# A change to a kernel

A Trainium2 kernel in Tile. Each change is traced through the code before it is run; then its result is given, and at the end why.

## The inputs

From the reference program:

~~~python
D_MODEL = 1024
BATCH = 1
SEQ = 1024
DEPTH = 1
HGRN_EXPAND = 128
HGRN_WIDTH = D_MODEL
HGRN_HEADS = HGRN_WIDTH // HGRN_EXPAND
HGRN_HEAD_V = HGRN_WIDTH // HGRN_HEADS
HGRN_CHUNK = 16
POOL_WINDOWS = (2, 4, 8, 16)
POOL_GROUPS = len(POOL_WINDOWS)
POOL_WIDTH = D_MODEL
POOL_GROUP_DIM = POOL_WIDTH // POOL_GROUPS
D_FF = 4 * D_MODEL
IN_COLS = 4 * HGRN_WIDTH + POOL_WIDTH + 2 * D_MODEL
DEEPNORM_ALPHA = (2.0 * DEPTH) ** 0.25
DEEPNORM_BETA = (8.0 * DEPTH) ** -0.25
LN_EPS = 1e-5
RMS_EPS = 1e-6
kernel_name = "hgrn2_multiscale_pool_gated_hybrid_deepnorm"
_drawn_inputs = setup_inputs
def setup_inputs(seed: int = 0) -> dict:
    key = jax.random.key(seed)
    ks = jax.random.split(key, 15)
    f32 = jnp.float32
    nrm = lambda k, s: jax.random.normal(k, s, f32)
    return {
        "x": nrm(ks[0], (BATCH, SEQ, D_MODEL)),
        "w_in": nrm(ks[1], (DEPTH, D_MODEL, IN_COLS)) * D_MODEL ** -0.5,
        "lb_logits": nrm(ks[2], (DEPTH + 1, HGRN_WIDTH)) * 0.5,
        "hgrn_norm_g": 1.0 + 0.05 * nrm(ks[3], (DEPTH, HGRN_WIDTH)),
        "w_a": nrm(ks[4], (DEPTH, HGRN_WIDTH, D_MODEL)) * HGRN_WIDTH ** -0.5,
        "w_pool": nrm(ks[5], (DEPTH, POOL_GROUPS, POOL_GROUP_DIM, POOL_GROUP_DIM)) * POOL_GROUP_DIM ** -0.5,
        "pool_scale": 1.0 + 0.05 * nrm(ks[6], (DEPTH, POOL_WIDTH)),
        "w_out": nrm(ks[7], (DEPTH, D_MODEL, D_MODEL)) * (D_MODEL ** -0.5) * DEEPNORM_BETA,
        "ln1_g": 1.0 + 0.05 * nrm(ks[8], (DEPTH, D_MODEL)),
        "ln1_b": 0.02 * nrm(ks[9], (DEPTH, D_MODEL)),
        "w_up": nrm(ks[10], (DEPTH, D_MODEL, D_FF)) * D_MODEL ** -0.5,
        "w_down": nrm(ks[11], (DEPTH, D_FF, D_MODEL)) * (D_FF ** -0.5) * DEEPNORM_BETA,
        "ln2_g": 1.0 + 0.05 * nrm(ks[12], (DEPTH, D_MODEL)),
        "ln2_b": 0.02 * nrm(ks[13], (DEPTH, D_MODEL)),
    }
def setup_inputs(seed=0):
    import zlib
    import numpy as np
    out = dict(_drawn_inputs(seed))
    spreads = {}
    factors = {'lb_logits': 6.24, 'hgrn_norm_g': 8.0, 'pool_scale': 4.593, 'ln1_b': 2.727, 'ln2_b': 2.755}
    for name, (base, spread) in spreads.items():
        noise = np.random.default_rng([zlib.crc32(name.encode()), seed]).standard_normal(out[name].shape)
        drawn = base * np.exp(spread * noise) if base else spread * noise
        out[name] = __import__('jax').numpy.asarray(drawn.astype(out[name].dtype))
    for name, factor in factors.items():
        out[name] = (out[name] * factor).astype(out[name].dtype)
    return out
~~~

## The kernel

This version passes the check below.

~~~python
import math
from contextlib import ExitStack, nullcontext
import concourse.bass as bass
import concourse.tile as tile
from concourse import mybir
from concourse.masks import make_identity
from concourse._compat import with_exitstack
F32 = mybir.dt.float32
F32R = mybir.dt.float32r
U32 = mybir.dt.uint32
AF = mybir.ActivationFunctionType
ALU = mybir.AluOpType
_TC = dict(schedule_with_timeline_sim=True)
P = 128
S = 1024
D = 1024
FF = 4096
KT = D // P
HEADS = 8
HALF = 512
CH = HALF // P
SUB = 16
NB = HALF // SUB
HALO = 16
LINE = 16
NW = 10
PRIO_LAST = 3000
QUARTER = HALF // 2
PRIO = 60
WINDOWS = (2, 4, 8, 16)
ALPHA = 2.0 ** 0.25
LN_EPS = 1e-5
RMS_EPS = 1e-6
QSCALE = float(P) ** -0.5
PSUM = bass.MemoryType.PSUM
@with_exitstack
def tile_hybrid_block(
    ctx: ExitStack,
    tc: tile.TileContext,
    x: bass.AP,
    w_in: bass.AP,
    lb_logits: bass.AP,
    hgrn_norm_g: bass.AP,
    w_a: bass.AP,
    w_pool: bass.AP,
    pool_scale: bass.AP,
    w_out: bass.AP,
    ln1_g: bass.AP,
    ln1_b: bass.AP,
    w_up: bass.AP,
    w_down: bass.AP,
    ln2_g: bass.AP,
    ln2_b: bass.AP,
    out: bass.AP,
):
    nc = tc.nc
    V, A, G, PE = nc.vector, nc.scalar, nc.gpsimd, nc.tensor
    x2, out2 = x[0], out[0]
    w_in, w_a, w_out, w_up, w_down, w_pool = (
        t[0] for t in (w_in, w_a, w_out, w_up, w_down, w_pool)
    )
    const = ctx.enter_context(tc.tile_pool(name="const", bufs=1))
    pp = ctx.enter_context(tc.tile_pool(name="pp", bufs=4, space=PSUM))
    hd = ctx.enter_context(tc.tile_pool(name="hd", bufs=1, space=bass.MemoryType.DRAM))
    stat = ctx.enter_context(tc.tile_pool(name="stat", bufs=1))
    pad = ctx.enter_context(tc.tile_pool(name="pad", bufs=1, side="right"))
    G.memset(pad.tile([P, 24], F32, name="pad_top"), 0.0)
    rows_scope, w_scope = ExitStack(), ExitStack()
    act = ctx.enter_context(tc.tile_pool(name="act", bufs=28))
    seq = [0]
    def nm(s):
        seq[0] += 1
        return f"{s}_{seq[0]}"
    def act_tile():
        return act.tile([P, 2, HALF], F32R, tag="act", name=nm("act"))
    def ps_tile(tag="pj", bufs=4):
        return pp.tile([P, HALF], F32, tag=tag, name=nm("ps_" + tag), bufs=bufs)
    def f(t):
        return t.bitcast(F32)
    def mm3(ps, terms):
        n = len(terms)
        for i, (wh, wl, xh, xl) in enumerate(terms):
            PE.matmul(ps, wh, xh, start=i == 0, stop=False)
            PE.matmul(ps, wh, xl, start=False, stop=False)
            PE.matmul(ps, wl, xh, start=False, stop=i == n - 1)
    def split_act(src):
        t = act_tile()
        hi, lo = t[:, 0], t[:, 1]
        A.copy(hi, src)
        V.tensor_sub(lo, src, f(hi))
        return hi, lo
    def split(src, tile_of):
        hi, lo = tile_of(), tile_of()
        A.copy(hi, src)
        V.tensor_sub(lo, src, f(hi))
        return hi, lo
    def split_into(t, src):
        A.copy(t[:, 0], src)
        V.tensor_sub(t[:, 1], src, f(t[:, 0]))
    ident = const.tile([P, P], F32, name="ident")
    make_identity(nc, ident)
    cmask = const.tile([P, P], F32, name="cmask")
    G.memset(cmask, 1.0)
    G.affine_select(
        out=cmask, in_=cmask, compare_op=ALU.is_ge, fill=0.0, base=0,
        pattern=[[1, P]], channel_multiplier=-1,
    )
    eps_rms = const.tile([P, 1], F32, name="eps_rms")
    G.memset(eps_rms, RMS_EPS)
    eps_ln = const.tile([P, 1], F32, name="eps_ln")
    G.memset(eps_ln, LN_EPS)
    inv_n = const.tile([P, HALO], F32, name="inv_n")
    for i in range(HALO):
        G.memset(inv_n[:, i : i + 1], 1.0 / (i + 1))
    r = [None] * 8
    xp = {name: [None] * CH for name in ("a11", "a12", "a22", "s1", "s2", "s3", "s4")}
    def transposed_parts(tiles, off, name, kp, tag):
        ps = ps_tile(tag, 2)
        for c in range(CH):
            PE.transpose(ps[:, c * P : (c + 1) * P], tiles[c][:, off + kp * P : off + (kp + 1) * P], ident)
        xp[name][kp] = act_tile()
        split_into(xp[name][kp], ps)
    s3_rows = [None] * CH
    def row_sums(t):
        a11, a12 = r[t - CH][:, :HALF], r[t - CH][:, HALF:]
        a21, a22 = r[t][:, :HALF], r[t][:, HALF:]
        s1, s3 = s1_rows[t - CH], s3_rows[t - CH]
        if s3 is None:
            V.tensor_add(s1, a21, a22)
            s3_rows[t - CH] = a21
            V.tensor_sub(a21, a11, a21)
            yield
        else:
            V.tensor_sub(s3, a11, a21)
            yield
            V.tensor_add(s1, a21, a22)
        V.tensor_sub(a11, s1, a11)
        yield
        V.tensor_sub(a12, a12, a11)
        yield
    def first_tokens(*names):
        for name in names:
            for kp in range(CH):
                transposed_parts(r[:CH], HALF if name == "a12" else 0, name, kp, "tr")
    def second_tokens(name, *tags):
        where = dict(s2=(r[:CH], 0), s3=(s3_rows, 0), s1=(s1_rows, 0), a22=(r[CH:], HALF), s4=(r[:CH], HALF))
        tiles, off = where[name]
        for kp in range(CH):
            transposed_parts(tiles, off, name, kp, tags[kp % len(tags)])
    def prod(ps, w, name, first):
        wh, wl = w
        for k in range(CH):
            th, tl = xp[name][k][:, 0], xp[name][k][:, 1]
            PE.matmul(ps, wh[:, k], th, start=first and k == 0, stop=False, skip_group_check=True)
            PE.matmul(ps, wh[:, k], tl, start=False, stop=False, skip_group_check=True)
            PE.matmul(ps, wl[:, k], th, start=False, stop=k == CH - 1, skip_group_check=True)
    def raw_tile():
        return wq.tile([P, CH, 2, P], F32, tag="raw", name=nm("raw"), bufs=2)
    def w_blocks(src, c1, c2, tile_of=raw_tile):
        raw = tile_of(), tile_of()
        def load(*which):
            for kh in range(2):
                rows_of = src[kh * HALF : (kh + 1) * HALF, :].rearrange("(k p) c -> p k c", p=P)
                if c2 == c1 + P and len(which) == 2:
                    done = nc.sync.dma_start(
                        out=raw[kh].rearrange("p k n c -> p k (n c)"), in_=rows_of[:, :, c1 : c1 + 2 * P]
                    )
                else:
                    for n in which:
                        c = (c1, c2)[n]
                        done = nc.sync.dma_start(out=raw[kh][:, :, n], in_=rows_of[:, :, c : c + P])
            return done
        return raw, load
    def loaded_blocks(*args):
        raw, load = w_blocks(*args)
        load(0, 1)
        return raw
    def w_tile():
        return wq.tile([P, CH, P], F32R, tag="w", name=nm("w"), bufs=NW)
    def w_part(src):
        return split(src, w_tile)
    def w_diff(a, b):
        t = wq.tile([P, CH, P], F32, tag="t", name=nm("t"), bufs=2)
        V.tensor_sub(t, a, b)
        return t
    n_c = [0]
    def c_wide():
        n_c[0] += 1
        pool, n = (wq, 2) if n_c[0] % 3 == 0 else (ca, 4)
        return pool.tile([P, HALF + 2 * HALO], F32, tag="c", name=nm("c"), bufs=n)[:, : HALO + HALF]
    spare = []
    def c_tile():
        return spare.pop() if spare else c_wide()[:, HALO:]
    def pair(raw, rooms, takes, pz_tag="pj", twin=False):
        b11, b12, b21, b22 = (raw[kh][:, :, n] for kh in range(2) for n in range(2))
        c, ps = {}, {}
        def copied(room, ps):
            t = room()
            A.copy(t, ps)
            return t
        def added(t, ps):
            V.tensor_add(t, t, ps)
            return t
        def t3():
            c["t"] = w_diff(b22, b12)
            return w_part(c["t"])
        def t2():
            V.tensor_add(c["t"], c["t"], b11)
            return w_part(c["t"])
        def t4():
            V.tensor_sub(c["t"], b21, c["t"])
            return w_part(c["t"])
        def t1():
            return w_part(w_diff(b12, b11))
        def p1(w):
            ps["a"] = ps_tile()
            prod(ps["a"], w, "a11", True)
            c[11] = copied(rooms[0], ps["a"])
        def p2(w):
            ps["c"] = ps_tile()
            prod(ps["c"], w, "a12", True)
        def p7(w):
            ps["z"] = ps_tile(pz_tag, 4 if pz_tag == "pj" else 2)
            prod(ps["z"], w, "s3", True)
            with tc.high_priority(PRIO):
                takes[0](added(c[11], ps["c"]))
                c[22] = copied(rooms[2], ps["z"])
        def p6(w):
            prod(ps["a"], w, "s2", False)
            with tc.high_priority(PRIO):
                c[21] = copied(rooms[1], ps["a"])
        def p4(w):
            prod(ps["z"], w, "a22", False)
            with tc.high_priority(PRIO):
                takes[2](added(c[21], ps["z"]))
        def p5(w):
            prod(ps["a"], w, "s1", False)
            with tc.high_priority(PRIO):
                takes[3](added(c[22], ps["a"]))
        def p3(w):
            prod(ps["a"], w, "s4", False)
            with tc.high_priority(PRIO):
                takes[1](ps["a"])
        def t0():
            return w_part(b11)
        def b_21():
            return w_part(b21)
        def b_22():
            return w_part(b22)
        return (
            ((t0,), ((t0, p1),)),
            ((b_21,), ((b_21, p2),)),
            *((((t3,), ((t3, p7),)), ((t2,), ((t2, p6),))) if twin else (((t3, t2), ((t2, p6), (t3, p7))),)),
            ((t4, t1) if twin else (t1, t4), ((t1, p5), (t4, p4))),
            ((b_22,), ((b_22, p3),)),
        )
    def run(*pairs, made=()):
        for i, steps in enumerate(zip(*pairs)):
            made_now = list(made[i]) if made else []
            if made_now:
                made_now.pop(0)()
            ws = [{operand: operand() for operand in operands} for operands, _ in steps]
            for n in range(len(ws[0])):
                if made_now:
                    made_now.pop(0)()
                for w, (_, products) in zip(ws, steps):
                    operand, product = products[n]
                    product(w[operand])
    def run_second(pairs, sums):
        def later(name, *tags, summed=False):
            def made():
                if summed:
                    for one in sums:
                        next(one)
                second_tokens(name, *tags)
            return made
        made = (
            (later("s3", "tr", "hg", summed=True), later("s2", "tr", summed=True)), (later("s1", "tr"),),
            (later("a22", "tr"), later("s4", "tr", summed=True)), (),
        )
        run(*(p[2:] for p in pairs), made=made)
    ca = ctx.enter_context(tc.tile_pool(name="ca", bufs=4, reuse_waits="tile"))
    s1_rows = [None] * CH
    wq = w_scope.enter_context(tc.tile_pool(name="wq", bufs=1, side="right", reuse_waits="tile"))
    with tc.tile_pool(name="xr", bufs=8, side="right", reuse_waits="tile") as xr:
        prm_r = xr.tile([32, P], F32, tag="prm", name="prm_r", bufs=1)
        nc.scalar.dma_start(out=prm_r[0:16, :], in_=lb_logits.rearrange("l (j p) -> (l j) p", p=P))
        nc.scalar.dma_start(out=prm_r[16:24, :], in_=hgrn_norm_g[0].rearrange("(j p) -> j p", p=P))
        nc.scalar.dma_start(out=prm_r[24:32, :], in_=pool_scale[0].rearrange("(j p) -> j p", p=P))
        prm = const.tile([P, 32], F32, name="prm")
        ps = ps_tile("tr", 2)
        PE.transpose(ps[:, 0:32], prm_r, ident[0:32, 0:32])
        V.tensor_copy(prm, ps[:, 0:32])
        g_col, pscale = prm[:, 16:24], prm[:, 24:32]
        lb = const.tile([P, 8], F32, name="lb")
        one_lb = const.tile([P, 8], F32, name="one_lb")
        e01 = const.tile([P, 16], F32, name="e01")
        V.tensor_max(lb, prm[:, 0:8], prm[:, 8:16])
        V.tensor_sub(e01[:, 0:8], prm[:, 0:8], lb)
        V.tensor_sub(e01[:, 8:16], prm[:, 8:16], lb)
        A.activation(e01, e01, AF.Exp)
        V.tensor_add(lb, e01[:, 0:8], e01[:, 8:16])
        V.reciprocal(lb, lb)
        V.tensor_mul(lb, lb, e01[:, 0:8])
        V.tensor_scalar(one_lb, lb, -1.0, 1.0, ALU.mult, ALU.add)
        for t in range(8):
            r[t] = xr.tile([P, D], F32, tag="xr", name=nm("xr"))
        s1_rows[:] = [xr.tile([P, HALF], F32, tag="s1", name=nm("s1"), bufs=CH) for _ in range(CH)]
        def load_x(t, i):
            w = slice(i * HALF, (i + 1) * HALF)
            nc.sync.dma_start(out=r[t][:, w], in_=x2[t * P : (t + 1) * P, w])
        blocks = [
            w_blocks(w_in, 0, D),
            w_blocks(w_in, 2 * D, 3 * D, lambda: xr.tile([P, CH, 2, P], F32, tag="raw", name=nm("raw"), bufs=2)),
        ]
        given = [[None] * 4 for _ in range(2)]
        def keep(n, i):
            def take(src):
                given[n][i] = src
            return take
        pairs = [
            pair(raw, (c_tile,) * 3, [keep(n, i) for i in range(4)], "hg", True) for n, (raw, _) in enumerate(blocks)
        ]
        for i in range(2):
            for t in range(CH):
                load_x(t, i)
            blocks[i][1](0)
        for t in range(CH, 8):
            for i in range(2):
                load_x(t, i)
        for _, load in blocks:
            load(1)
        for i, name in enumerate(("a11", "a12")):
            first_tokens(name)
            run(*(p[i : i + 1] for p in pairs))
        s3_rows[:] = [c_tile() for _ in range(CH)]
        run_second(pairs, [row_sums(t) for t in range(CH, 8)])
    def dram(name, width=HALF):
        return hd.tile([P, width], F32, tag=name, name=name)
    od = [[dram(f"o{h}_{u}") for u in range(2)] for h in range(HEADS)]
    gad = [[dram(f"ga{j}_{u}") for u in range(2)] for j in range(8)]
    gbd = [[dram(f"gb{j}_{u}") for u in range(2)] for j in range(8)]
    pod = [[dram(f"po{j}_{u}") for u in range(2)] for j in range(8)]
    pbd = [[dram(f"pb{j}_{u}") for u in range(2)] for j in range(8)]
    osd = {name: [dram(f"{name}_{kp}") for kp in range(CH)] for name in ("s1", "s2", "s3", "s4")}
    merged = [[None] * KT for _ in range(2)]
    def raw_rows(src, k2, cc):
        raw = raw_tile().rearrange("p k n c -> p (k n c)").rearrange("p (k c) -> p k c", c=HALF)
        rows_of = src[k2 * P : (k2 + 2) * P, cc * HALF : (cc + 1) * HALF].rearrange("(k p) c -> p k c", p=P)
        nc.sync.dma_start(out=raw, in_=rows_of)
        return raw
    def row_tile():
        return w_tile().rearrange("p k c -> p (k c)")
    def loaded(src, tile_of):
        t = tile_of()
        nc.sync.dma_start(out=t, in_=src)
        return t
    def o_operand(name):
        where = dict(a11=lambda kp: od[kp][0], a12=lambda kp: od[kp + CH][0], a22=lambda kp: od[kp + CH][1])
        for kp in range(CH):
            src = where[name](kp) if name in where else osd[name][kp]
            xp[name][kp] = act_tile()
            split_into(xp[name][kp], loaded(src, c_tile))
    def o_sums(kp, tile_of=c_tile):
        a11, a21, a12, a22 = (loaded(od[k][u], tile_of) for k, u in ((kp, 0), (kp, 1), (kp + CH, 0), (kp + CH, 1)))
        V.tensor_add(a22, a21, a22)
        V.tensor_sub(a21, a11, a21)
        V.tensor_sub(a11, a22, a11)
        V.tensor_sub(a12, a12, a11)
        for name, t in zip(("s3", "s2", "s1", "s4"), (a21, a11, a22, a12)):
            nc.sync.dma_start(out=osd[name][kp], in_=t)
    with tc.tile_pool(name="tmp", bufs=1, side="right", reuse_waits="tile") as tmp:
        starts = tmp.tile([P, NB // 2, SUB], F32, name="starts")
        G.memset(starts, 0.0)
        G.memset(starts[:, :, 0:1], 1.0)
        att = [tmp.tile([P, CH, P], F32, name=f"att{i}") for i in range(1)]
        for t in att:
            G.memset(t, 0.0)
        def tt(tag, bufs=1):
            return tmp.tile([P, HALF], F32, tag=tag, name=nm(tag), bufs=bufs)
        def small(tag, shape, bufs=2):
            n = math.prod(shape[1:])
            t = tmp.tile([P, max(n, LINE)], F32, tag=tag, name=nm(tag), bufs=bufs)[:, :n]
            return t if len(shape) == 2 else t.rearrange("p (a b) -> p a b", b=shape[2])
        def head_inputs(h):
            fs, qs, og, vs = ([None, None] for _ in range(4))
            def room(ring, tag):
                ring[1] = tt(tag, 3)
                return ring[1]
            def take_f(u):
                def take(src):
                    t = fs[u] = fs[u] or tt("f", 3)
                    A.activation(t, src, AF.Sigmoid)
                    A.activation(t, t, AF.Identity, bias=lb[:, h : h + 1], scale=one_lb[:, h : h + 1])
                return take
            def take_q(u):
                def take(src):
                    t = qs[u] = tt("q", 3)
                    A.activation(t, src, AF.Sigmoid)
                    V.scalar_tensor_tensor(t, src, QSCALE, t, ALU.mult, ALU.mult)
                return take
            def take_og(u):
                def take(src):
                    t = og[u] = og[u] or tt("og", 3)
                    A.activation(t, src, AF.Sigmoid)
                return take
            def take_v(u):
                def take(src):
                    ps = ps_tile("tr", 2)
                    for c in range(CH):
                        PE.transpose(ps[:, c * P : (c + 1) * P], src[:, c * P : (c + 1) * P], ident)
                    vs[u] = tmp.tile([P, CH, P], F32, tag="v", name=nm("v"), bufs=3)
                    A.copy(vs[u].rearrange("p c d -> p (c d)"), ps)
                return take
            takes = (take_q(0), take_f(0), take_q(1), take_f(1)), (take_v(0), take_og(0), take_v(1), take_og(1))
            if h == 0:
                for ts, srcs in zip(takes, given):
                    for i in (0, 2, 3, 1):
                        ts[i](srcs[i])
            else:
                run(pair(loaded_blocks(w_in, h * P, D + h * P), (c_tile, c_tile, lambda: room(fs, "f")), takes[0]))
                raw = loaded_blocks(w_in, 2 * D + h * P, 3 * D + h * P)
                run(pair(raw, (c_tile, c_tile, lambda: room(og, "og")), takes[1]))
            return fs, qs, og, vs
        def gates(j):
            spare = j == KT - 1
            rooms = [lambda tag=tag: tt(tag, 3) for tag in ("q", "f", "og")] if spare else (c_tile,) * 3
            def take(dst, src=None):
                def put(t):
                    s = (tt("v", 3) if spare else c_tile()) if src else t
                    A.activation(s, t, AF.Sigmoid)
                    nc.sync.dma_start(out=dst, in_=s)
                return put
            run(pair(
                loaded_blocks(w_in, 5 * D + j * P, 6 * D + j * P), rooms,
                (take(gad[j][0]), take(gbd[j][0], True), take(gad[j][1]), take(gbd[j][1])),
            ))
        def pool_products(g):
            tags = iter(("q", "f", "og", "v") * 3)
            def room():
                return tt(next(tags), 3)
            raw = raw_tile().rearrange("p k n c -> p (k n c)")[:, : 2 * 2 * P].rearrange("p (k c) -> p k c", c=2 * P)
            nc.sync.dma_start(out=raw, in_=w_pool[g].rearrange("(k p) c -> p k c", p=P))
            wh, wl = split(raw, lambda: w_tile().rearrange("p k c -> p (k c)").rearrange("p (k c) -> p k c", c=2 * P))
            for u in range(2):
                pl = [split(loaded(pod[2 * g + i][u], room), row_tile) for i in range(2)]
                for i in range(2):
                    w = slice(i * P, (i + 1) * P)
                    j = 2 * g + i
                    t = loaded(gbd[j][u], room)
                    ps = ps_tile("hg", 2)
                    mm3(ps, [(wh[:, c, w], wl[:, c, w], *pl[c]) for c in range(2)])
                    V.scalar_tensor_tensor(t, ps, pscale[:, j : j + 1], t, ALU.mult, ALU.mult)
                    nc.sync.dma_start(out=pbd[j][u], in_=t)
        def pooled(g):
            j, win = 2 * g, WINDOWS[g]
            def mean(c, u):
                for lo in (QUARTER, 0):
                    pv = c[:, lo : lo + HALO + QUARTER]
                    cur = pv
                    for lev in range(g + 1):
                        s = 1 << lev
                        nx = small("pA" if lev % 2 == 0 else "pC", [P, HALO + QUARTER + HALO], 1)[:, : HALO + QUARTER]
                        V.tensor_add(nx[:, 2 * s - 1 :], cur[:, 2 * s - 1 :], cur[:, s - 1 : HALO + QUARTER - s])
                        cur = nx
                    n = HALO
                    if u == 0 and lo == 0:
                        n += win - 1
                        V.tensor_mul(cur[:, HALO:n], cur[:, HALO:n], inv_n[:, : win - 1])
                        V.tensor_sub(pv[:, HALO:n], cur[:, HALO:n], pv[:, HALO:n])
                    V.scalar_tensor_tensor(pv[:, n:], cur[:, n:], 1.0 / win, pv[:, n:], ALU.mult, ALU.subtract)
            def put(c, i, u):
                nc.sync.dma_start(out=pod[j + i][u], in_=c[:, HALO:])
            wide = [[None, None], [None, None]]
            before = small("bef", [P, HALO])
            def room(i, u):
                wide[i][u] = c_wide()
                return wide[i][u][:, HALO:]
            def first(c, i):
                G.memset(c[:, :HALO], 0.0)
                mean(c, 0)
                put(c, i, 0)
            def second(c, i):
                mean(c, 1)
                put(c, i, 1)
            def take_11(_):
                c = wide[0][0]
                A.copy(before, c[:, HALF:])
                first(c, 0)
            def take_21(_):
                c = wide[0][1]
                A.copy(c[:, :HALO], before)
                second(c, 0)
            def take_12(ps):
                c, c22 = c_wide(), wide[1][1]
                A.copy(c[:, HALO:], ps)
                A.copy(c22[:, :HALO], c[:, HALF:])
                first(c, 1)
                second(c22, 1)
            run(pair(
                loaded_blocks(w_in, 4 * D + j * P, 4 * D + (j + 1) * P),
                (lambda: room(0, 0), lambda: room(0, 1), lambda: room(1, 1)), (take_11, take_12, take_21, lambda _: None),
            ))
        def blk(t):
            return t.rearrange("p (b s) -> p b s", s=SUB)
        def pairs_of(t):
            return t.rearrange("p (b e s) -> p b e s", e=2, s=SUB)
        def half64(t, e):
            return t.rearrange("p (c e b s) -> p c e b s", e=2, b=2, s=2 * SUB)[:, :, e]
        def bc(a, shape):
            return a.unsqueeze(len(a.shape)).to_broadcast(shape)
        def hgrn(h, u, ft, q, v, og, state):
            fd = tt("tA")
            for i in range(2):
                w = slice(i * QUARTER, (i + 1) * QUARTER)
                V.tensor_tensor_scan(fd[:, w], starts.rearrange("p b s -> p (b s)"), ft[:, w], 1.0, ALU.max, ALU.mult)
            k = ft
            A.activation(k, ft, AF.Identity, bias=cmask[:, P - 1 : P], scale=-1.0)
            r = tt("tC")
            for i in range(CH):
                w = slice(i * P, (i + 1) * P)
                V.reciprocal(r[:, w], fd[:, w])
            T = small("T", [P, NB])
            G.tensor_copy(T, blk(fd)[:, :, SUB - 1])
            T2 = T.rearrange("p (b e) -> p b e", e=2)
            p32 = small("p32", [P, CH, 4])
            p32f = p32.rearrange("p c b -> p (c b)")
            G.tensor_mul(p32f, T2[:, :, 0], T2[:, :, 1])
            p64 = small("p64", [P, CH, 2])
            p32p = p32f.rearrange("p (b e) -> p b e", e=2)
            G.tensor_mul(p64.rearrange("p c e -> p (c e)"), p32p[:, :, 0], p32p[:, :, 1])
            dec = small("dec", [P, CH])
            G.tensor_mul(dec, p64[:, :, 0], p64[:, :, 1])
            eq = small("eq", [P, CH, 4])
            G.memset(eq[:, :, 0:1], 1.0)
            G.tensor_copy(eq[:, :, 1], p32[:, :, 0])
            G.tensor_copy(eq[:, :, 2], p64[:, :, 0])
            G.tensor_mul(eq[:, :, 3], p64[:, :, 0], p32[:, :, 2])
            ek = small("ek", [P, CH, 4])
            G.memset(ek[:, :, 3:4], 1.0)
            G.tensor_copy(ek[:, :, 2], p32[:, :, 3])
            G.tensor_copy(ek[:, :, 1], p64[:, :, 1])
            G.tensor_mul(ek[:, :, 0], p64[:, :, 1], p32[:, :, 1])
            V.tensor_mul(q, q, fd)
            kc = tt("tD")
            V.tensor_mul(kc, k, r)
            kr = tt("tE")
            V.tensor_mul(blk(kr), blk(kc), bc(T, [P, NB, SUB]))
            A.copy(pairs_of(kc)[:, :, 0], pairs_of(kr)[:, :, 0])
            qc = tt("tF")
            A.copy(pairs_of(qc)[:, :, 1], pairs_of(q)[:, :, 1])
            V.tensor_mul(
                pairs_of(qc)[:, :, 0], pairs_of(q)[:, :, 0],
                bc(pairs_of(r)[:, :, 0, SUB - 1], [P, NB // 2, SUB]),
            )
            V.tensor_mul(pairs_of(q)[:, :, 1], pairs_of(q)[:, :, 1], bc(T2[:, :, 0], [P, NB // 2, SUB]))
            V.tensor_mul(pairs_of(kr)[:, :, 0], pairs_of(kr)[:, :, 0], bc(T2[:, :, 1], [P, NB // 2, SUB]))
            q64 = tmp.tile([P, CH, 2, 32], F32, tag="q64", name=nm("q64"))
            k64 = tmp.tile([P, CH, 2, 32], F32, tag="k64", name=nm("k64"))
            A.copy(q64[:, :, 0], half64(q, 1)[:, :, 0])
            V.tensor_mul(q64[:, :, 1], half64(q, 1)[:, :, 1], bc(p32[:, :, 2], [P, CH, 32]))
            A.copy(k64[:, :, 1], half64(kr, 0)[:, :, 1])
            V.tensor_mul(k64[:, :, 0], half64(kr, 0)[:, :, 0], bc(p32[:, :, 1], [P, CH, 32]))
            qi = tt("tA")
            b32 = lambda t: t.rearrange("p (b s) -> p b s", s=32)
            V.tensor_mul(b32(qi), b32(q), bc(eq.rearrange("p c b -> p (c b)"), [P, 16, 32]))
            ke = tt("tC")
            V.tensor_mul(b32(ke), b32(kr), bc(ek.rearrange("p c b -> p (c b)"), [P, 16, 32]))
            pt = ps_tile("tr", 2)
            for c in range(CH):
                PE.transpose(pt[:, c * P : (c + 1) * P], ke[:, c * P : (c + 1) * P], ident)
            ket = tt("tH")
            A.copy(ket, pt)
            ds = ps_tile("hg", 2)
            for c in range(CH):
                PE.matmul(ds[:, c * P : (c + 1) * P], ket[:, c * P : (c + 1) * P], v[:, c], start=True, stop=True)
            st = tt("st", 2)
            for c in range(CH):
                o = st[:, c * P : (c + 1) * P]
                if state is None and c == 0:
                    V.tensor_copy(o, ds[:, 0:P])
                else:
                    prev = state[:, 3 * P :] if c == 0 else st[:, (c - 1) * P : c * P]
                    V.scalar_tensor_tensor(o, prev, dec[:, c : c + 1], ds[:, c * P : (c + 1) * P], ALU.mult, ALU.add)
            sc = ps_tile("hg", 2)
            for c in range(CH):
                w = slice(c * P, (c + 1) * P)
                PE.matmul(sc[:, w], kc[:, w], qc[:, w], start=True, stop=True)
            for c in range(CH):
                PE.matmul(
                    sc[0:64, c * P + 64 : (c + 1) * P],
                    k64[:, c].rearrange("p a b -> p (a b)"),
                    q64[:, c].rearrange("p a b -> p (a b)"),
                    start=True, stop=True,
                )
            for c in range(CH):
                for b in (0, 2):
                    lo = c * P + b * 32
                    PE.matmul(
                        sc[b * 32 : b * 32 + 32, lo + 32 : lo + 64],
                        kr[:, lo : lo + 32], q[:, lo + 32 : lo + 64], start=True, stop=True,
                    )
            at = att[(2 * h + u) % 1]
            V.copy_predicated(
                at, cmask.bitcast(U32).unsqueeze(1).to_broadcast([P, CH, P]),
                sc.rearrange("p (c t) -> p c t", t=P),
            )
            o = ps_tile("hg", 2)
            for c in range(CH):
                w = slice(c * P, (c + 1) * P)
                first = state is None and c == 0
                PE.matmul(o[:, w], at[:, c], v[:, c], start=True, stop=first)
                if not first:
                    prev = state[:, 3 * P :] if c == 0 else st[:, (c - 1) * P : c * P]
                    PE.matmul(o[:, w], qi[:, w], prev, start=False, stop=True)
            ss = small("ss", [P, CH])
            on = tt("tH")
            for c in range(CH):
                w = slice(c * P, (c + 1) * P)
                A.activation(on[:, w], o[:, w], AF.Square, accum_out=ss[:, c : c + 1])
            A.activation(ss, ss, AF.Sqrt, bias=eps_rms, scale=1.0 / P)
            V.reciprocal(ss, ss)
            for c in range(CH):
                w = slice(c * P, (c + 1) * P)
                A.activation(on[:, w], o[:, w], AF.Copy, scale=ss[:, c : c + 1])
            pt = ps_tile("tr", 2)
            for c in range(CH):
                PE.transpose(pt[:, c * P : (c + 1) * P], on[:, c * P : (c + 1) * P], ident)
            V.scalar_tensor_tensor(og, pt, g_col[:, h : h + 1], og, ALU.mult, ALU.mult)
            nc.sync.dma_start(out=od[h][u], in_=og)
            return st
        EXTRAS = {(h, 1): (("pooled", h),) for h in range(4)}
        EXTRAS[4, 1] = (("gates", 0),)
        EXTRAS[5, 1] = ("gates", 1), ("o_sums", 0)
        EXTRAS[6, 1] = ("gates", 2), ("gates", 3), ("o_sums", 1)
        EXTRAS[7, 0] = (
            ("gates", 4), ("pool_products", 0), ("gates", 5), ("pool_products", 1), ("gates", 6), ("pool_products", 2),
            ("o_sums", 2), ("gates", 7), ("pool_products", 3),
        )
        nxt = head_inputs(0)
        for h in range(HEADS):
            fs, qs, og, vs = nxt
            state = None
            for u in range(2):
                with tc.high_priority(PRIO_LAST) if (h, u) == (HEADS - 1, 1) else nullcontext():
                    state = hgrn(h, u, fs[u], qs[u], vs[u], og[u], state)
                    if (h, u) == (HEADS - 1, 1):
                        tags = iter(("tD", "tE", "tF", "tC"))
                        o_sums(h - CH, lambda: tt(next(tags)))
                if h + 1 < HEADS and u:
                    nxt = head_inputs(h + 1)
                for what, j in EXTRAS.get((h, u), ()):
                    dict(gates=gates, pooled=pooled, pool_products=pool_products, o_sums=o_sums)[what](j)
    wo = []
    def out_row(raw, tile_of):
        hi, lo = tile_of()
        A.copy(hi, raw)
        V.tensor_sub(lo, raw, f(hi))
        wo.append((hi, lo))
    def parts_of(tile_of):
        def two():
            t = tile_of()
            return t[:, 0], t[:, 1]
        return two
    with tc.tile_pool(name="mg", bufs=1, side="right", reuse_waits="tile") as mg:
        def mg_tile(tag, bufs):
            return lambda: mg.tile([P, HALF], F32, tag=tag, name=nm(tag), bufs=bufs)
        parked = {}
        def gated(j, u, park):
            def take(src):
                t = loaded(gad[j][u], mg_tile("ga", 11))
                V.tensor_mul(t, t, src)
                V.tensor_add(t, t, loaded(pbd[j][u], mg_tile("gb", 3)))
                if park:
                    parked[u, j] = t
                else:
                    merged[u][j] = split_act(t)
            return take
        def mg_raw():
            return mg.tile([P, CH, 2, P], F32, tag="raw", name=nm("raw"), bufs=2)
        def a_pair(p):
            raw = loaded_blocks(w_a, 2 * p * P, (2 * p + 1) * P, mg_raw if p % 2 else raw_tile)
            room = mg_tile("room", 4)
            takes = [gated(2 * p + i, u, p < 2) for u in range(2) for i in range(2)]
            return pair(raw, (c_tile, room, room), takes, "hg", True)
        def unpark(*which):
            for u, j in which:
                merged[u][j] = split_act(parked[u, j])
        def out_rows_of(*ks):
            for k in ks:
                out_row(loaded(w_out[k * P : (k + 1) * P, :HALF], mg_tile("row", 2)), parts_of(act_tile))
        names = (("a11",), ("a12",), ("s3",), ("s2",), ("s1", "a22"), ("s4",))
        two = [a_pair(p) for p in range(2)]
        for i, of in enumerate(names):
            for name in of:
                o_operand(name)
            run(*(p[i : i + 1] for p in two))
        two = [a_pair(p) for p in range(2, 4)]
        then = (
            lambda: unpark((0, 0), (0, 1), (0, 2), (0, 3)), lambda: out_rows_of(0, 1, 2, 3), lambda: out_rows_of(4, 5, 6, 7),
            lambda: None, lambda: None, lambda: None,
        )
        for i, after in enumerate(then):
            run(*(p[i : i + 1] for p in two))
            after()
        unpark((1, 0), (1, 1), (1, 2), (1, 3))
    rows = rows_scope.enter_context(tc.tile_pool(name="rows", bufs=8, reuse_waits="tile"))
    def stats(t, cc, st):
        V.bn_stats(st[:, cc], t[:, cc * HALF : (cc + 1) * HALF])
    def layer_norm(t, st, gamma, beta, fast=0):
        mv = stat.tile([P, 4], F32, tag="lmv", name=nm("lmv"), bufs=4)
        mean, rstd = mv[:, 0:1], mv[:, 2:3]
        V.bn_aggr(mv[:, 0:2], st)
        A.activation(rstd, mv[:, 1:2], AF.Sqrt, bias=eps_ln)
        if fast:
            parts = [slice(i, i + D // fast) for i in range(0, D, D // fast)]
            for w in parts:
                V.scalar_tensor_tensor(t[:, w], t[:, w], mean, gamma[:, w], ALU.subtract, ALU.mult)
            V.reciprocal(rstd, rstd)
            for w in parts:
                V.scalar_tensor_tensor(t[:, w], t[:, w], rstd, beta[:, w], ALU.mult, ALU.add)
            return
        V.reciprocal(rstd, rstd)
        V.tensor_scalar(mv[:, 3:4], mean, rstd, -1.0, ALU.mult, ALU.mult)
        A.activation(t, t, AF.Identity, bias=mv[:, 3:4], scale=rstd)
        V.tensor_mul(t, t, gamma)
        G.tensor_add(t, t, beta)
    def stat_tile():
        return stat.tile([P, 2, 6], F32, tag="lst", name=nm("lst"), bufs=8)
    def ln_params(tile_of, *srcs):
        out = []
        for src in srcs:
            out.append(tile_of())
            nc.scalar.dma_start(out=out[-1], in_=src.to_broadcast([P, D]))
        return out
    NP = FF // P // 2
    hid = [[hd.tile([P, HALF], F32, tag=f"h{i}_{s}", name=f"h{i}_{s}") for s in range(7)] for i in range(NP)]
    xd = [hd.tile([P, D], F32, tag=f"x{t}", name=f"x{t}") for t in range(8)]
    s1_rows[:] = [c_tile() for _ in range(CH)]
    s3_rows[:] = [None] * CH
    with tc.tile_pool(name="wo", bufs=1, side="right", reuse_waits="tile") as mp:
        st1 = [None] * 8
        g1, b1 = ln_params(lambda: f(act_tile()).rearrange("p a b -> p (a b)"), ln1_g, ln1_b)
        for k2 in range(0, KT, 2):
            raw = raw_rows(w_out, k2, 1)
            for k in range(2):
                n = len(wo)
                out_row(raw[:, k], (
                    (lambda: (row_tile(), row_tile())) if n < 10 else
                    parts_of(act_tile if n < 12 else lambda: mp.tile([P, 2, HALF], F32R, tag="wo", name=nm("wo"), bufs=4))
                ))
        def mix(t, cc):
            u, c = divmod(t, CH)
            if cc == 0:
                r[t] = rows.tile([P, D], F32, tag="rows", name=nm("r"))
                st1[t] = stat_tile()
                nc.sync.dma_start(out=r[t], in_=x2[t * P : (t + 1) * P, :])
            ps = ps_tile()
            w = slice(c * P, (c + 1) * P)
            mm3(ps, [(merged[u][k][0][:, w], merged[u][k][1][:, w], *wo[cc * KT + k]) for k in (0, 1, 2, 3, 4, 6, 5, 7)])
            rc = r[t][:, cc * HALF : (cc + 1) * HALF]
            V.scalar_tensor_tensor(rc, rc, ALPHA, ps, ALU.mult, ALU.add)
            stats(r[t], cc, st1[t])
            if cc == 1:
                layer_norm(r[t], st1[t], g1, b1, 2 if t >= 6 else 0)
                for i in range(2 if t == 7 else 1):
                    w = slice(i * HALF, (i + 1) * HALF) if t == 7 else slice(0, D)
                    nc.sync.dma_start(out=xd[t][:, w], in_=r[t][:, w])
                if CH <= t < 7:
                    list(row_sums(t))
        for cc in range(2):
            for t in range(CH):
                mix(t, cc)
        first_tokens("a11", "a12")
        for t in range(CH, 8):
            for cc in range(2):
                mix(t, cc)
    M = 4
    def down_rows(b, out):
        rows_of = w_down[b * M * 2 * P : (b + 1) * M * 2 * P, :].rearrange("(n s p) c -> s p n c", s=2, p=P)
        def load(s, n, behind):
            with tc.issue_after(behind.ins):
                nc.sync.dma_start(out=out[s][:, n : n + 2], in_=rows_of[s][:, n : n + 2])
        return [lambda behind, s=s, n=n: load(s, n, behind) for s in range(2) for n in range(0, M, 2)]
    with tc.tile_pool(name="up", bufs=1, side="right", reuse_waits="tile") as up:
        n_c[0] = 0
        def c_wide():
            n_c[0] += 1
            pool, n = ((ca, 4), (up, 4), (ca, 4), (up, 4), (wq, 2))[n_c[0] % 5]
            return pool.tile([P, HALF + 2 * HALO], F32, tag="c", name=nm("c"), bufs=n)[:, : HALO + HALF]
        def up_raw_tile():
            return up.tile([P, CH, 2, P], F32, tag="raw", name=nm("raw"), bufs=2)
        def relu2(t, src):
            A.activation(t, src, AF.Relu)
            A.activation(t, t, AF.Square)
            return t
        def units(i, raw):
            h = [None] * 4
            def put(slot, t):
                nc.sync.dma_start(out=hid[i][slot], in_=t)
            def take(n):
                def take(src):
                    h[n] = relu2(c_tile() if n == 1 else src, src)
                return take
            def last(src):
                take(1)(src)
                h11, h12, h21, h22 = h
                s1 = c_tile()
                V.tensor_add(s1, h21, h22)
                put(4, s1)
                put(3, h22)
                V.tensor_sub(h21, h11, h21)
                put(5, h21)
                put(0, h11)
                s2 = c_tile()
                V.tensor_sub(s2, s1, h11)
                put(2, s2)
                s4 = c_tile()
                V.tensor_sub(s4, h12, s2)
                put(1, h12)
                put(6, s4)
            return pair(raw, (c_tile,) * 3, (take(0), last, take(2), take(3)), "hg", i < 2)
        def up_blocks(i):
            return w_blocks(w_up, i * 2 * P, i * 2 * P + P, (raw_tile, up_raw_tile, lambda: room_raw.pop())[2 if i == 2 else i % 2])
        blocks = [up_blocks(i) for i in range(2)]
        for _, load in blocks:
            load(0, 1)
        pairs = [units(i, raw) for i, (raw, _) in enumerate(blocks)]
        for p in pairs:
            run(p[:2])
        run_second(pairs, [row_sums(7)])
        rows_scope.close()
        fw = ctx.enter_context(tc.tile_pool(name="fw", bufs=1, reuse_waits="tile"))
        ws0 = [fw.tile([P, M, D], F32, tag="draw", name=nm("draw"), bufs=2) for _ in range(2)]
        room_raw = [ws0[0][:, n : n + 1].rearrange("p m (k n c) -> p (m k) n c", k=CH, n=2) for n in range(2)]
        for i in range(2, NP):
            raw, load = up_blocks(i)
            if i == 2:
                spare[:] = [ws0[1][:, n // 2, n % 2 * HALF : (n % 2 + 1) * HALF] for n in range(7)]
            w_load = load(0, 1)
            if i == NP - 2:
                for part in down_rows(0, ws0):
                    part(w_load)
            run(units(i, raw))
        def high_low(tile_of):
            return tile_of(), tile_of()
        hf = [f(act_tile()) for _ in range(2)]
        dh = [high_low(act_tile) for _ in range(4)]
        dw = [high_low(act_tile) for _ in range(4)]
        t1, t2 = f(act_tile()), [f(act_tile()) for _ in range(2)]
        touched, h_load = set(), []
        def turn(ring):
            ring.append(ring.pop(0))
            return ring[-1]
        def add_to(t, n, ps):
            y = r[t][:, n * HALF : (n + 1) * HALF]
            if (t, n) not in touched:
                V.scalar_tensor_tensor(y, y, ALPHA, ps, ALU.mult, ALU.add)
                touched.add((t, n))
            else:
                V.tensor_add(y, y, ps)
        def quarters(ws, g):
            return [ws[s][:, g * 2 : g * 2 + 2, n * HALF : (n + 1) * HALF] for s in range(2) for n in range(2)]
        def parts(hi, lo, src):
            A.copy(hi, src)
            V.tensor_sub(lo, src, f(hi))
            return hi, lo
        steps = (
            ("p1", 0, 1, True, (0, 0)), ("p7", 5, 0, True, (1, 1)), ("p6", 2, 1, False, (1, 0)),
            ("p4", 3, 0, False, (1, 0)), ("p5", 4, 1, False, (1, 1)), ("p3", 6, 1, False, (0, 1)),
            ("p2", 1, 0, True, (0, 0)),
        )
        NBLK = NP // M
        banks = [[ps_tile() for _ in range(CH)], [ps_tile(tag, 2) for tag in ("hg", "hg", "tr", "tr")]]
        ws = ws0
        def down_operands(b, name, slot):
            ops = []
            for g in range(2):
                h, (hh, hl), (wh, wl) = turn(hf), turn(dh), turn(dw)
                for p in range(2):
                    h_load[:] = [nc.sync.dma_start(out=h[:, p], in_=hid[b * M + g * 2 + p][slot])]
                b11, b12, b21, b22 = quarters(ws, g)
                if name == "p7":
                    V.tensor_sub(t2[g], b22, b12)
                elif name == "p6":
                    V.tensor_add(t2[g], t2[g], b11)
                elif name == "p4":
                    V.tensor_sub(t2[g], b21, t2[g])
                elif name == "p5":
                    V.tensor_sub(t1, b12, b11)
                src = dict(p1=b11, p2=b21, p7=t2[g], p6=t2[g], p4=t2[g], p5=t1, p3=b22)[name]
                ops.append((*parts(hh, hl, h), *parts(wh, wl, src)))
            return ops
        def down_tile(ops, chain, fresh, c):
            ps = banks[1 - chain][c]
            w = slice(c * P, (c + 1) * P)
            for n in range(M):
                hh, hl, wh, wl = (t[:, n % 2] for t in ops[n // 2])
                PE.matmul(ps, hh[:, w], wh, start=fresh and n == 0, stop=False, skip_group_check=True)
                PE.matmul(ps, hh[:, w], wl, start=False, stop=False, skip_group_check=True)
                PE.matmul(ps, hl[:, w], wh, start=False, stop=n == M - 1, skip_group_check=True)
            return ps
        def load_y(u):
            for t in range(u * CH, u * CH + CH):
                r[t] = (
                    f(act_tile()).rearrange("p a b -> p (a b)") if t < 7 else dr.tile([P, D], F32, tag="y7", name="y7")
                )
                nc.gpsimd.dma_start(out=r[t], in_=xd[t])
        name, slot, chain, fresh, (u, nh) = steps[0]
        ops = down_operands(0, name, slot)
        done = [(c, down_tile(ops, chain, fresh, c)) for c in range(CH)]
        ops = down_operands(0, *steps[1][:2])
        load_y(0)
        for c, ps in done:
            add_to(c, nh, ps)
    def last_norm(t):
        mv = stat.tile([P, 4], F32, tag="lmv", name=nm("lmv"), bufs=4)
        if t == CH - 1:
            V.bn_aggr(mv[:, 0:2], st1[t])
            A.activation(mv[:, 2:3], mv[:, 1:2], AF.Sqrt, bias=eps_ln)
        else:
            junk = dr.tile([P, D], F32, tag="junk", name=nm("junk"))
            A.activation(junk, r[t], AF.Copy, accum_out=mv[:, 3:4])
            A.activation(mv[:, 0:1], mv[:, 3:4], AF.Copy, scale=-1.0 / D)
            A.activation(junk, r[t], AF.Square, bias=mv[:, 0:1], accum_out=mv[:, 1:2])
            A.activation(mv[:, 2:3], mv[:, 1:2], AF.Sqrt, bias=eps_ln, scale=1.0 / D)
        n = 2 if t == CH - 1 else 1
        parts = [slice(i, i + D // n) for i in range(0, D, D // n)]
        for w in parts:
            op = ALU.subtract if t == CH - 1 else ALU.add
            V.scalar_tensor_tensor(r[t][:, w], r[t][:, w], mv[:, 0:1], g2[:, w], op, ALU.mult)
        V.reciprocal(mv[:, 2:3], mv[:, 2:3])
        for w, eng in zip(parts, (nc.sync, nc.scalar)):
            V.scalar_tensor_tensor(r[t][:, w], r[t][:, w], mv[:, 2:3], b2[:, w], ALU.mult, ALU.add)
            eng.dma_start(out=out2[t * P : (t + 1) * P, w], in_=r[t][:, w])
    w_scope.close()
    dr = ctx.enter_context(tc.tile_pool(name="dr", bufs=1, side="right", reuse_waits="tile"))
    hf.append(dr.tile([P, 2, HALF], F32, tag="hf", name=nm("hf")))
    load_y(1)
    for b in range(NBLK):
        if b:
            ws = ws_nxt
        last = b == NBLK - 1
        if last:
            for ring in (dh, dw):
                t = fw.tile([P, M, 2, HALF], F32R, tag="draw", name=nm("dx"), bufs=2)
                ring[:0] = [(t[:, n], t[:, n + 1]) for n in (0, 2)]
        for i, (name, slot, chain, fresh, (u, nh)) in enumerate(steps):
            if b == 0 and i == 0:
                continue
            if i == 2 and not last:
                ws_nxt = [(fw if b % 2 else dr).tile([P, M, D], F32, tag="draw", name=nm("draw"), bufs=2) for _ in range(2)]
                draws = down_rows(b + 1, ws_nxt)
            if i > 2 and not last and draws:
                draws.pop(0)(h_load[0])
            if i == 2 and last:
                g2, b2 = ln_params(lambda: dr.tile([P, D], F32, tag="ln", name=nm("ln"), bufs=2), ln2_g, ln2_b)
            if last and name == "p3":
                break
            if b or i > 1:
                ops = down_operands(b, name, slot)
            for c in range(CH):
                t = u * CH + c
                add_to(t, nh, down_tile(ops, chain, fresh, c))
                if last and name == "p5":
                    last_norm(t)
    ends = steps[-2:]
    ops = [down_operands(NBLK - 1, name, slot) for name, slot, *_ in ends]
    for i, c in ((0, 0), (0, 1), (1, 0), (0, 2), (1, 1), (1, 2), (0, 3), (1, 3)):
        _, _, chain, fresh, (_, nh) = ends[i]
        ps = down_tile(ops[i], chain, fresh, c)
        with tc.high_priority(PRIO) if c == CH - 1 else nullcontext():
            add_to(c, nh, ps)
            if c == CH - 1:
                st1[c] = st1[c] if i else stat_tile()
                stats(r[c], nh, st1[c])
            if i:
                last_norm(c)
_INS = [
    "x", "w_in", "lb_logits", "hgrn_norm_g", "w_a", "w_pool", "pool_scale", "w_out",
    "ln1_g", "ln1_b", "w_up", "w_down", "ln2_g", "ln2_b",
]
_OUTS = [((1, 1024, 1024), "float32")]
def kernel(**inputs):
    import numpy as _np
    import concourse.bacc as _bacc
    import concourse.tile as _tile
    from concourse import mybir as _mybir
    from concourse.bass_utils import run_bass_kernel_spmd as _run
    nc = _bacc.Bacc("TRN2", target_bir_lowering=False, num_devices=1)
    arrays, args = {}, []
    for name in _INS:
        a = _np.ascontiguousarray(inputs[name])
        arrays[f"in_{name}_dram"] = a
        args.append(nc.dram_tensor(f"in_{name}_dram", a.shape, _mybir.dt.from_np(a.dtype), kind="ExternalInput").ap())
    for i, (shape, dtype) in enumerate(_OUTS):
        dt = _mybir.dt.from_np(_np.dtype(dtype))
        args.append(nc.dram_tensor(f"out_{i}_dram", shape, dt, kind="ExternalOutput").ap())
    with _tile.TileContext(nc, **_TC) as tc:
        tile_hybrid_block(tc, *args)
    r = _run(nc, [arrays], core_ids=[0])
    got = tuple(r.results[0][f"out_{i}_dram"] for i in range(len(_OUTS)))
    return got[0]
~~~

## The check

Each version is built for the chip and then run in the instruction-level simulator with its race detector on. The run must end, and the outputs must be finite and agree with the reference within bounds. A version can fail by a data race, a semaphore race, a deadlock, NaN or inf, wrong values, a read of memory that it has not written, or a refusal by the build. The simulator fills memory that was never written with NaN and refuses most reads of bytes that still belong to an earlier tile. Tile gives a tile its slot at its first write; tiles of one tag take their slots in the order in which the code first writes them, while other ready work may be reordered; a deadlock over slots is found when the kernel is built.

## Change 1, to the kernel above

~~~diff
--- before.py
+++ after.py
@@ -435,11 +435,12 @@
                 loaded_blocks(w_in, 5 * D + j * P, 6 * D + j * P), rooms,
                 (take(gad[j][0]), take(gbd[j][0], True), take(gad[j][1]), take(gbd[j][1])),
             ))
-        def pool_products(g):
+        def early_products(g):
             tags = iter(("q", "f", "og", "v") * 3)
-            def room():
-                return tt(next(tags), 3)
-            raw = raw_tile().rearrange("p k n c -> p (k n c)")[:, : 2 * 2 * P].rearrange("p (k c) -> p k c", c=2 * P)
+            raw = raw_tile().rearrange("p k n c -> p (k n c)")[:, : 2 * 2 * P]
+            pool_products(g, raw, lambda: tt(next(tags), 3))
+        def pool_products(g, raw, room, *where):
+            raw = raw.rearrange("p (k c) -> p k c", c=2 * P)
             nc.sync.dma_start(out=raw, in_=w_pool[g].rearrange("(k p) c -> p k c", p=P))
             wh, wl = split(raw, lambda: w_tile().rearrange("p k c -> p (k c)").rearrange("p (k c) -> p k c", c=2 * P))
             for u in range(2):
@@ -448,7 +449,7 @@
                     w = slice(i * P, (i + 1) * P)
                     j = 2 * g + i
                     t = loaded(gbd[j][u], room)
-                    ps = ps_tile("hg", 2)
+                    ps = ps_tile(*where)
                     mm3(ps, [(wh[:, c, w], wl[:, c, w], *pl[c]) for c in range(2)])
                     V.scalar_tensor_tensor(t, ps, pscale[:, j : j + 1], t, ALU.mult, ALU.mult)
                     nc.sync.dma_start(out=pbd[j][u], in_=t)
@@ -634,8 +635,8 @@
         EXTRAS[5, 1] = ("gates", 1), ("o_sums", 0)
         EXTRAS[6, 1] = ("gates", 2), ("gates", 3), ("o_sums", 1)
         EXTRAS[7, 0] = (
-            ("gates", 4), ("pool_products", 0), ("gates", 5), ("pool_products", 1), ("gates", 6), ("pool_products", 2),
-            ("o_sums", 2), ("gates", 7), ("pool_products", 3),
+            ("gates", 4), ("early_products", 0), ("gates", 5), ("early_products", 1), ("gates", 6), ("early_products", 2),
+            ("o_sums", 2), ("gates", 7),
         )
         nxt = head_inputs(0)
         for h in range(HEADS):
@@ -650,7 +651,7 @@
                 if h + 1 < HEADS and u:
                     nxt = head_inputs(h + 1)
                 for what, j in EXTRAS.get((h, u), ()):
-                    dict(gates=gates, pooled=pooled, pool_products=pool_products, o_sums=o_sums)[what](j)
+                    dict(gates=gates, pooled=pooled, early_products=early_products, o_sums=o_sums)[what](j)
     wo = []
     def out_row(raw, tile_of):
         hi, lo = tile_of()
@@ -679,7 +680,7 @@
         def mg_raw():
             return mg.tile([P, CH, 2, P], F32, tag="raw", name=nm("raw"), bufs=2)
         def a_pair(p):
-            raw = loaded_blocks(w_a, 2 * p * P, (2 * p + 1) * P, mg_raw if p % 2 else raw_tile)
+            raw = loaded_blocks(w_a, 2 * p * P, (2 * p + 1) * P, raw_tile if p % 2 else mg_raw)
             room = mg_tile("room", 4)
             takes = [gated(2 * p + i, u, p < 2) for u in range(2) for i in range(2)]
             return pair(raw, (c_tile, room, room), takes, "hg", True)
@@ -695,6 +696,8 @@
             for name in of:
                 o_operand(name)
             run(*(p[i : i + 1] for p in two))
+            if i == 1:
+                pool_products(3, mg_tile("row", 2)(), mg_tile("ga", 11), "tr", 2)
         two = [a_pair(p) for p in range(2, 4)]
         then = (
             lambda: unpark((0, 0), (0, 1), (0, 2), (0, 3)), lambda: out_rows_of(0, 1, 2, 3), lambda: out_rows_of(4, 5, 6, 7),
~~~

### Trace

1. The hunks in order.
 - `early_products(g)` now carries the old staging (raw_tile, tags q/f/og/v). `pool_products(g, raw, room, *where)` takes its staging buffer, its room source and its PSUM tag from the caller.
 - `ps_tile("hg", 2)` becomes `ps_tile(*where)`.
 - `EXTRAS[7, 0]` names `early_products` for g = 0, 1, 2 and drops group 3. The dispatch dict follows.
 - `a_pair`: even p now loads into mg tag "raw", odd p into wq tag "raw".
 - In the first six-step loop over w_a, after i == 1, group 3 runs with mg "row" as staging, mg "ga" as room and PSUM "tr".

2. Names and shapes. `early_products` calls `pool_products`, which is defined a few lines below and bound before any call. Both live in the function's scope, so the later call in the mg block resolves. Early raw is `raw_tile()` flattened to 1024 floats and cut to 512, then viewed `"p (k c)"` with c = 256: [128, 2, 256]. Group 3's raw is `mg.tile([P, HALF])`, also 512 floats, giving the same view. The DMA source `w_pool[3]` is [256, 256], viewed [128, 2, 256], so the shapes match. Does the late call touch the closed tmp pool? Its room is `mg_tile("ga", 11)` and its splits use `w_tile` and `row_tile` in wq, which stays open until `w_scope.close()`. No `tt` is reached, because that lambda exists only in `early_products`.

3. PSUM of the early calls. `where` is empty, so `ps_tile()` means tag "pj" with 4 bufs, not "hg". Could that block against `gates`? A gates pair holds ps["a"], ps["c"] and ps["z"] in pj, three of four, and its reads of them all appear in the code before `run` returns. Each early call takes four pj tiles one after another, and each is freed by its own `V.scalar_tensor_tensor(t, ps, ...)`. The following gates pair waits only on those. No wait points forward in the code.

4. PSUM of the late call. At i == 1 of the first two pairs, p1 and p2 have run for both: a and c of pair 0 and of pair 1, four pj tiles, all held (a until p3, c until `added(c[11], ps["c"])` in p7). A pj request here would wait on p7, which comes later. The call passes `"tr", 2`, so no pj is requested. Who else holds tr? The pairs here use "pj" and "hg". The last earlier tr users are `hgrn(7, 1)`'s two transposes, read by `A.copy(ket, pt)` and the og product. The four late tiles rotate through two banks, each freed by its VectorE read. The bank total stays 4 + 2 + 2 = 8. mm3 starts each whole 512-column bank with start=True and has it alone, so no other group's written bits share the bank.

5. Tag "w", NW = 10. The late call holds wh and wl (2), then hi and lo for two channels (4) at u = 0. At u = 1 another 4 are asked for, making 10 even with nothing of u = 0 freed. Do w tiles of the pair steps stay held across the call? Step i = 1 made `b_21` parts, two per pair, read only by p2's matmuls, which precede it. The tile carried between steps, `c["t"]`, is tag "t". So the four b_21 tiles free themselves before the late ones need their space.

6. Tag "ga", 11 slots. Does the late use steal space from parked tiles? Rooms: two pod loads and two gbd loads per u, 8 in all. The first parked tile is only taken in p7, at i = 2, so none is live yet. A pod room is freed after its split; a gbd room is freed after `dma_start(out=pbd[j][u], in_=t)`. Then come the 8 parked tiles, leaving 3 slots for pairs 2 and 3.
 - The second loop parks nothing. At its i = 0 `unpark((0, 0) .. (0, 3))` frees four before its first take at i = 2, as before. Each unparked tile is freed by its split_act.
 - Takes run at `high_priority(PRIO)`, yet first writes of one tag keep code order, and the pool's ga tiles need nothing from a take.

7. Correction of a possible worry in step 6: if slots rotated strictly, a second-loop take could fall on a parked (1, *) tile that frees only at the end. In the old order that ring would be stuck at the sixth take, with parked order (0,0), (0,2), (1,1), .... Slots come from a free pool, and after the eight transients are released the count of free slots is the same as before.

8. Tag "row", 2 slots: one tile here, read by A.copy and V.tensor_sub in split, then free. `out_rows_of` asks for its rows only in the second loop. Sizes and bufs of every mg tag are unchanged, so the pool does not grow.

9. Raw swap. Pair 0 takes both mg raws, pair 1 both wq raws; pairs 2 and 3 take them again after the first pairs' last reads (`b_22` at i = 5, already in the code). wq's raws are next wanted by `raw_rows(w_out, ...)`, after pair 3's steps. mg's raws lie where tmp was and can wait on `hgrn(7, 1)` and `o_sums(3)`. Do those need a w_a load? `hgrn` reads fs, qs, vs, og and `o_sums` reads od; neither does. Closed. c_tile's counter is untouched, since neither version of the pool products calls it.

10. Data order through DRAM. pod[6], pod[7] are written by `pooled(3)` after (3, 1). gbd[6], gbd[7] are written by gates 6 and 7 in `EXTRAS[7, 0]`. pbd[6], pbd[7] are now written in the first mg loop. First readers: `gated(j, u, ...)` for pair 3, j = 6 and 7, built in the second loop with takes from its i = 2. Pairs 0 and 1 read pbd[0..3] and pair 2 pbd[4..5], all from the early calls. Each write precedes its read in the code, and Tile draws the waits from the accesses to the same DRAM tiles, so DMA completion is waited on. The Trainium skill's DMA page says same-queue order would not suffice; the semaphore is what holds here.

11. Removal from `EXTRAS[7, 0]`. Group 3 used q/f/og/v rooms after gates 7. With it gone, `hgrn(7, 1)` and the closing of tmp have fewer tiles to wait for, and nothing else read them. Engines stay legal: PSUM is read by VectorE only, with one PSUM tensor input, and pscale is a [P, 1] SBUF column of `prm` in const. Arithmetic and term order are unchanged, so values match the old ones.

12. Weighing: no fault was found. The riskiest new access is the PSUM tile taken while four pj banks are held open, closed by the arguments `"tr", 2`. Next is the later pbd[6..7] write, closed by pair 3's takes coming only in the second loop. The forecast is that the version builds and passes.

Verdict before the run: it passes the check (chance of passing: 90 in 100).

### Result

The version passed the check.

## Why change 1 passed

A near version deadlocked:

~~~text
DeadlockException: Deadlock detected!
Tile raw_1411_7040 (needed by I-7041, InstDMACopy from kernel.py::443) is waiting for a slot of tag 'raw' of pool 'wq' (bufs=2); all of that tag's slots are held by raw_1379_6924, raw_1380_6925.
Tile ga_1498_7342 (needed by I-7343, InstDMACopy from kernel.py::356) is waiting for a slot of tag 'ga' of pool 'mg' (bufs=11); all of that tag's slots are held by ga_1414_7046, ga_1417_7052, ga_1420_7058, ga_1422_7069, ga_1424_7080, ga_1427_7086, ga_1430_7092, ga_1432_7103, ga_1449_7160, ga_1453_7182, ga_1496_7323.
[cut]
~~~

From that version to this one:

~~~diff
--- before.py
+++ after.py
@@ -438,7 +438,8 @@
         def early_products(g):
             tags = iter(("q", "f", "og", "v") * 3)
-            pool_products(g, lambda: tt(next(tags), 3))
-        def pool_products(g, room, *where):
-            raw = raw_tile().rearrange("p k n c -> p (k n c)")[:, : 2 * 2 * P].rearrange("p (k c) -> p k c", c=2 * P)
+            raw = raw_tile().rearrange("p k n c -> p (k n c)")[:, : 2 * 2 * P]
+            pool_products(g, raw, lambda: tt(next(tags), 3))
+        def pool_products(g, raw, room, *where):
+            raw = raw.rearrange("p (k c) -> p k c", c=2 * P)
             nc.sync.dma_start(out=raw, in_=w_pool[g].rearrange("(k p) c -> p k c", p=P))
             wh, wl = split(raw, lambda: w_tile().rearrange("p k c -> p (k c)").rearrange("p (k c) -> p k c", c=2 * P))
@@ -697,5 +698,5 @@
             run(*(p[i : i + 1] for p in two))
             if i == 1:
-                pool_products(3, mg_tile("ga", 11), "tr", 2)
+                pool_products(3, mg_tile("row", 2)(), mg_tile("ga", 11), "tr", 2)
         two = [a_pair(p) for p in range(2, 4)]
         then = (
~~~

The easiest place to break was the staging for `w_pool[3]`. After i == 1 both `wq` "raw" slots belong to pair 1 (`raw_tile if p % 2 else mg_raw`), whose `t1` and `b_22` still read them at i = 4 and i = 5. `mg_tile("row", 2)()` asks for an untouched tag instead: `out_rows_of` wants "row" only in the second loop. The DMA can therefore start, both splits run, and the eight "ga" rooms free before the parked tiles need them.

The near version staged through `raw_tile()` inside `pool_products`. Its message has `raw_1411_7040` waiting on `raw_1379_6924` and `raw_1380_6925`, likely pair 1's blocks. Of the 11 "ga" holders, the eight numbered 1414 to 1432 are likely group 3's rooms and the other three likely parked tiles. A further "ga" tile, likely a take of the pairs, then found no slot. So the staging waited for pair 1's last read of one of its blocks, a take of the pairs waited for "ga", and the "ga" rooms waited for splits and products that come after the staged weights. The message does not show what held back pair 1's reads of its blocks; likely its "w" tiles, which the code first writes after group 3's.

The rule, from the code's order and the message: a tile inserted midway through a pair must not need a slot that the pair releases only later, if that release itself waits for the inserted work, through slots the work holds or through tiles of one tag that the code first writes after the work's own.

The trace in hindsight. Step 8 decided the case: "row" has two slots, one is used, and no other request comes before the second loop. Step 9 rightly has pair 1 in `wq`'s raws, with the last read by `b_22` at i = 5, but never joins that to the staging choice. Step 6 likewise says the rooms need nothing from a take without saying that they need the staged weights, which can be loaded here thanks to "row". Step 12 ranks the PSUM tag as riskiest, whereas the near version's deadlock came from staging with the same `"tr", 2`. Step 7 relied on slots coming from a free pool. The pass settles the doubts about "w" with its count of 10, the raw swap and the late pbd writes for the build and simulator only; a chip run is not run.

To carry over. When work is moved between the steps of interleaved products, check for every tile it asks for, staging included, whether that tag's holders are released only by later steps. Then check whether the moved work keeps slots that those later steps need.
